# A change to a kernel

A Trainium2 kernel in Tile for eight cores. Each change is traced through the code before it is run; then its result is given, and at the end why.

## The reference

~~~python
import math
import jax, jax.numpy as jnp
from jax import lax
import numpy as np
D_MODEL = 2048
BATCH = 1
SEQ = 256
DEPTH = 2
N_HEADS = 8
N_KV_HEADS = 2
HEAD_DIM = 128
GQA_GROUP = N_HEADS // N_KV_HEADS
ATTN_WIDTH = N_HEADS * HEAD_DIM
KV_WIDTH = N_KV_HEADS * HEAD_DIM
Q_BLOCK = 128
ROPE_THETA = 10000.0
ROPE_PAIRS = HEAD_DIM // 4
N_FOURIER_GROUPS = 8
FOURIER_GROUP_CH = 128
FOURIER_WIDTH = N_FOURIER_GROUPS * FOURIER_GROUP_CH
OFF_Q = 0
OFF_K = OFF_Q + ATTN_WIDTH
OFF_V = OFF_K + KV_WIDTH
OFF_F = OFF_V + KV_WIDTH
OFF_GA = OFF_F + FOURIER_WIDTH
OFF_GF = OFF_GA + D_MODEL
IN_WIDTH = OFF_GF + D_MODEL
D_FF = 5632
CONV_W = 3
N_META = 16
GRID_W = 64
NORM_EPS = 1e-6
kernel_name = "hybrid_gqa_fourier_convffn_encoder"
def _rmsnorm(x, g):
    xf = x.astype(jnp.float32)
    y = xf * lax.rsqrt(jnp.mean(xf * xf, axis=-1, keepdims=True) + NORM_EPS)
    return (y * g.astype(jnp.float32)).astype(x.dtype)
def _rope_half(x, cos, sin):
    x1, x2 = jnp.split(x, 2, axis=-1)
    c = cos[:, None, :]
    s = sin[:, None, :]
    return jnp.concatenate([x1 * c - x2 * s, x1 * s + x2 * c], axis=-1)
def _rope_2d(x, cos_r, sin_r, cos_c, sin_c):
    half = HEAD_DIM // 2
    return jnp.concatenate([_rope_half(x[..., :half], cos_r, sin_r),
                            _rope_half(x[..., half:], cos_c, sin_c)], axis=-1)
def _attend_block(qb, k, v):
    scale = 1.0 / math.sqrt(HEAD_DIM)
    s = jnp.einsum('bqkgd,bskd->bkgqs', qb, k, preferred_element_type=jnp.float32) * scale
    p = jax.nn.softmax(s, axis=-1).astype(v.dtype)
    return jnp.einsum('bkgqs,bskd->bqkgd', p, v)
def _dwconv3_centred(u, w, b):
    up = jnp.pad(u, ((0, 0), (1, 1), (0, 0)))
    return up[:, :-2] * w[0] + up[:, 1:-1] * w[1] + up[:, 2:] * w[2] + b
def setup_float32(seed: int = 0) -> dict:
    key = jax.random.key(0)
    ks = jax.random.split(key, 16)
    f32 = jnp.float32
    n = lambda k, shape, fan_in: jax.random.normal(k, shape, f32) * (fan_in ** -0.5)
    return {
        "x": jax.random.normal(ks[0], (BATCH, SEQ, D_MODEL), f32),
        "meta_tokens": jax.random.normal(ks[1], (N_META, D_MODEL), f32),
        "norm_mix": 1.0 + 0.05 * jax.random.normal(ks[2], (DEPTH, D_MODEL), f32),
        "norm_ffn": 1.0 + 0.05 * jax.random.normal(ks[3], (DEPTH, D_MODEL), f32),
        "w_in": n(ks[4], (DEPTH, D_MODEL, IN_WIDTH), D_MODEL),
        "b_gate": 0.02 * jax.random.normal(ks[5], (DEPTH, 2 * D_MODEL), f32),
        "q_norm": 1.0 + 0.05 * jax.random.normal(ks[6], (DEPTH, HEAD_DIM), f32),
        "k_norm": 1.0 + 0.05 * jax.random.normal(ks[7], (DEPTH, HEAD_DIM), f32),
        "w_attn_br": n(ks[8], (DEPTH, ATTN_WIDTH, D_MODEL), ATTN_WIDTH),
        "w_four": n(ks[9], (DEPTH, FOURIER_WIDTH, D_MODEL), FOURIER_WIDTH),
        "w_out": n(ks[10], (DEPTH, D_MODEL, D_MODEL), D_MODEL),
        "w_up": n(ks[11], (DEPTH, D_MODEL, 2 * D_FF), D_MODEL),
        "w_conv": n(ks[12], (DEPTH, CONV_W, D_FF), CONV_W),
        "b_conv": 0.02 * jax.random.normal(ks[13], (DEPTH, D_FF), f32),
        "w_down": n(ks[14], (DEPTH, D_FF, D_MODEL), D_FF),
    }
def reference_float32(x, meta_tokens, norm_mix, norm_ffn, w_in, b_gate, q_norm, k_norm,
              w_attn_br, w_four, w_out, w_up, w_conv, b_conv, w_down):
    B, n_tok, D = x.shape
    ROWS = n_tok // GRID_W
    L = n_tok + N_META
    n_blocks = n_tok // Q_BLOCK
    f32 = jnp.float32
    rows = jnp.repeat(jnp.arange(ROWS, dtype=f32), GRID_W)
    cols = jnp.tile(jnp.arange(GRID_W, dtype=f32), ROWS)
    zeros_meta = jnp.zeros((N_META,), f32)
    pos_r = jnp.concatenate([zeros_meta, rows])
    pos_c = jnp.concatenate([zeros_meta, cols])
    inv_freq = 1.0 / (ROPE_THETA ** (jnp.arange(ROPE_PAIRS, dtype=f32) / ROPE_PAIRS))
    ang_r = pos_r[:, None] * inv_freq[None, :]
    ang_c = pos_c[:, None] * inv_freq[None, :]
    cos_r, sin_r = jnp.cos(ang_r).astype(x.dtype), jnp.sin(ang_r).astype(x.dtype)
    cos_c, sin_c = jnp.cos(ang_c).astype(x.dtype), jnp.sin(ang_c).astype(x.dtype)
    meta = jnp.broadcast_to(meta_tokens.astype(x.dtype)[None], (B, N_META, D))
    h_stream = jnp.concatenate([meta, x], axis=1)
    for i in range(DEPTH):
        h = _rmsnorm(h_stream, norm_mix[i])
        proj = h @ w_in[i]
        q = proj[..., OFF_Q:OFF_K].reshape(B, L, N_HEADS, HEAD_DIM)
        k = proj[..., OFF_K:OFF_V].reshape(B, L, N_KV_HEADS, HEAD_DIM)
        v = proj[..., OFF_V:OFF_F].reshape(B, L, N_KV_HEADS, HEAD_DIM)
        f = proj[..., OFF_F:OFF_GA]
        gates = proj[..., OFF_GA:] + b_gate[i]
        g_attn = jax.nn.sigmoid(gates[..., :D])
        g_four = jax.nn.sigmoid(gates[..., D:])
        q = _rope_2d(_rmsnorm(q, q_norm[i]), cos_r, sin_r, cos_c, sin_c)
        k = _rope_2d(_rmsnorm(k, k_norm[i]), cos_r, sin_r, cos_c, sin_c)
        q = q.reshape(B, L, N_KV_HEADS, GQA_GROUP, HEAD_DIM)
        o_meta = _attend_block(q[:, :N_META], k, v).reshape(B, N_META, ATTN_WIDTH)
        q_blocks = q[:, N_META:].reshape(B, n_blocks, Q_BLOCK, N_KV_HEADS, GQA_GROUP, HEAD_DIM)
        q_blocks = jnp.moveaxis(q_blocks, 1, 0)
        o_real = lax.map(lambda qb: _attend_block(qb, k, v), q_blocks)
        o_real = jnp.moveaxis(o_real, 0, 1).reshape(B, n_tok, ATTN_WIDTH)
        attn = jnp.concatenate([o_meta, o_real], axis=1)
        a_br = attn @ w_attn_br[i]
        fg = f.reshape(B, L, N_FOURIER_GROUPS, FOURIER_GROUP_CH).astype(jnp.float32)
        fr = jnp.fft.fft2(fg, axes=(1, 3), norm="ortho").real.astype(x.dtype)
        s_br = fr.reshape(B, L, FOURIER_WIDTH) @ w_four[i]
        merged = g_attn * a_br + g_four * s_br
        h_stream = h_stream + merged @ w_out[i]
        h2 = _rmsnorm(h_stream, norm_ffn[i])
        up = h2 @ w_up[i]
        u_gate = _dwconv3_centred(up[..., :D_FF], w_conv[i], b_conv[i])
        u_val = up[..., D_FF:]
        h_stream = h_stream + (jax.nn.silu(u_gate) * u_val) @ w_down[i]
    return h_stream[:, N_META:]
_drawn_inputs = setup_float32
def setup_float32(seed=0):
    import zlib
    import numpy as np
    out = dict(_drawn_inputs(seed))
    spreads = {}
    factors = {'b_gate': 8.0, 'q_norm': 8.0, 'k_norm': 8.0, 'b_conv': 4.121}
    for name, (base, spread) in spreads.items():
        noise = np.random.default_rng([zlib.crc32(name.encode()), seed]).standard_normal(out[name].shape)
        drawn = base * np.exp(spread * noise) if base else spread * noise
        out[name] = __import__('jax').numpy.asarray(drawn.astype(out[name].dtype))
    for name, factor in factors.items():
        out[name] = (out[name] * factor).astype(out[name].dtype)
    return out
def setup_inputs():
    return {k: jnp.asarray(v).astype(jnp.bfloat16) for k, v in setup_float32(0).items()}
def reference(**inputs):
    out = reference_float32(**{k: v.astype(jnp.float32) for k, v in inputs.items()})
    return jax.tree.map(lambda v: v.astype(jnp.bfloat16), out)
~~~

## The kernel

This version passes the check below. Parts that the changes do not touch are left out, as marked.

~~~python
from contextlib import ExitStack
# ... lines 2 to 7 stand in the diff
AF = mybir.ActivationFunctionType
OP = mybir.AluOpType
AX = mybir.AxisListType
E = mybir.EngineType
L = 272
D = 2048
EPS = 1e-6
ALL = ("core_a", "core_b", "hbm")
KT = [(0, 128), (128, 128), (256, 16)]
NMAX = 146
RNG = [
    dict(win=[(0, 146), (146, 272)], mid=[(0, 146), (146, 272)], out=[(0, 145), (145, 272)]),
    dict(win=[(0, 145), (145, 272)], mid=[(15, 145), (145, 272)], out=[(16, 144), (144, 272)]),
]
LOADS_IN_FLIGHT = 3
def input_shard_spec():
    return {
# ... lines 25 to 31 stand in the diff
    }
def _constants():
    rows = np.concatenate([np.zeros(16), np.repeat(np.arange(4), 64)])
# ... lines 35 to 42 left out
    cs = np.concatenate([np.cos(a), np.sin(a)], 1)
# ... lines 44 to 46 left out
    cl = np.zeros((128, 3, 2, L))
# ... lines 48 to 55 left out
    tail = cl[0:16, 2].reshape(16, -1).astype(np.float16)
# ... lines 57 to 59 left out
def kernel(tc, ins, outs):
    nc = tc.nc
    out = outs[0]
    sp, act, dve, pool, pe = nc.sync, nc.scalar, nc.vector, nc.gpsimd, nc.tensor
# ... lines 64 to 66 left out
    tail_d = nc.inline_tensor(tail_np, name="c_tail")
# ... lines 68 to 77 left out
    ):
# ... lines 79 to 81 left out
        def psum(name="b"):
            return pp.tile([128, 512], F32, name=name, tag="b")
        def grid(p, k, n):
            return p[:, 0:k * n].rearrange("p (k n) -> p k n", k=k)
# ... lines 86 to 92 stand in the diff
        vr0 = cp.tile([16, 128], BF, name="vr0")
        xm2 = sta.tile([128, 256], BF, name="xm2")
        act.dma_start(out=vr0[:], in_=ins["norm_mix"][0].rearrange("(k p) -> k p", p=128))
        sp.dma_start(out=xt[:, 0], in_=x[0, 0:128])
        act.dma_start(out=full[:], in_=full_d[:, :])
        act.dma_start(out=xm[:], in_=meta[:, :])
        sp.dma_start(out=xt[:, 1], in_=x[0, 128:256])
        act.dma_start(out=xm2[:], in_=meta[:, :].rearrange("t (c f) -> (t c) f", c=8))
# ... lines 101 to 112 stand in the diff
            loads.append(i)
        def cols(l, name, src, off, n, base=0, flight=LOADS_IN_FLIGHT):
            t = W[name]
# ... lines 116 to 120 left out
        wi, wu, wd = ins["w_in"], ins["w_up"], ins["w_down"]
        def load_in(l):
            first = l == 0
# ... lines 124 to 126 left out
            cols(l, "q", wi, pid * 128, 128, flight=fl)
            if first:
                sp.dma_start(out=rot[:], in_=rot_d[:, :])
            cols(l, "k", wi, (pid // 4) * 128 + 1024, 128, flight=fl)
            cols(l, "v", wi, (pid // 4) * 128 + 1280, 128, flight=fl)
# ... lines 132 to 138 stand in the diff
            cols(l, "wf", ins["w_four"], 0, 256, flight=fl)
            cols(l, "wa", ins["w_attn_br"], 0, 256, flight=fl)
            cols(l, "wo", ins["w_out"], 0, 256, flight=fl)
        def load_up(l, part):
            if part == 0:
                cols(l, "G0", wu, pid * 704, 256)
            else:
                cols(l, "GV", wu, pid * 704 + 256, 448)
# ... lines 147 to 156 stand in the diff
        load_down(0)
# ... lines 158 to 165 stand in the diff
        one32 = cp.tile([128, 128], F32, name="one32")
        epsb = cp.tile([128, 1], F32, name="epsb")
        dummy = cp.tile([128, 1], F32, name="dummy")
        ss = ap.tile([128, 3], F32, name="ss")
        pool.memset(epsb[:], EPS)
        pool.memset(oneb[:], 1.0)
# ... lines 172 to 182 stand in the diff
                pool.dma_start(out=vr1[r:r + 2, :],
                               in_=ins["b_gate"][l, bass.ds(pidp * 256 + 2048 * g, 256)].rearrange("(k p) -> k p", p=128))
# ... lines 185 to 190 left out
        pool.dma_start(out=xo, in_=x[0, :, bass.ds(pidp * 256, 256)].rearrange("(t p) c -> p t c", p=128))
        pool.dma_start(out=xmo, in_=meta[:, bass.ds(pidp * 256, 256)])
        cosT, sinT = rot[:, 0:L], rot[:, L:2 * L]
# ... lines 194 to 211 stand in the diff
                pe.matmul(p[:, (k % 4) * 128:(k % 4 + 1) * 128], xt[:, i, k * 128:(k + 1) * 128], idb[:], start=True,
                          stop=True)
            o = 16 + 128 * i
            if on_dve:
                dve.tensor_tensor(out=h0[:, 4 * kb:4 * kb + 4, o:o + 128], in0=grid(p, 4, 128),
# ... lines 217 to 223 left out
        p = psum("pm")
        for k in range(16):
            pe.matmul(p[:, k * 16:(k + 1) * 16], xm[:, k * 128:(k + 1) * 128], idb[:16, :16], start=True, stop=True)
        dve.tensor_tensor(out=h0[:, :, 0:16], in0=grid(p, 16, 16), in1=g0[:].unsqueeze(2).to_broadcast([128, 16, 16]),
                          op=OP.mult)
# ... lines 229 to 234 stand in the diff
        rp = ap.tile([128, L], F32, name="rp")
        rpi = ap.tile([128, L], F32, name="rpi")
        cc_ = ap.tile([128, L], F32, name="cc_")
# ... lines 238 to 274 left out
        hs = ap.tile([128, 2, L], F32, name="hs")
        gr = ap.tile([128, 2, L], F32, name="gr")
        st_pool.__exit__(None, None, None)
        lp = stack.enter_context(tc.sbuf_pool(name="late", bufs=1, reuse_waits="tile"))
        sets = [[ap.tile([128, 16 * NMAX], BF, name=f"set{i}{j}") for j in range(2)] for i in range(3)]
        ssr = [ap.tile([8, NMAX], F32, name=f"ssr{i}") for i in range(6)]
        AG = "R p f -> S p R f"
        groups = [list(range(8))]
        def slots(t, n, dt=BF, base=0):
            v = t[:] if dt == BF else t[:].bitcast(dt)
            return v[:, base:base + 8 * n].rearrange("p (r f) -> p r f", r=8)
        def f32t(name):
            return lp.tile([128, 2 * NMAX], F32, name=name, tag="f", bufs=6)
        def b16t(name, dt=BF):
            return lp.tile([128, 2 * NMAX], dt, name=name, tag="h", bufs=5)
        def v2(t, n):
            return t[:, 0:2 * n].rearrange("p (k n) -> p k n", k=2)
# ... lines 292 to 303 stand in the diff
        class Exchange:
            def __init__(self, cc):
                self.cc, self.n = cc, 0
            def sem(self):
                self.n += 1
                return self.cc.sems[self.n - 1]
            def send(self, dst, src, pattern=AG, kind="repeat", sem=None):
                s = sem or self.sem()
                self.cc.remote_dma_broadcast_einops(dst, src, remote_sem=s, **{kind: pattern})
                return s, dst
            def wait(self, token, *more):
                self.cc.wait_inc(token[0], 16 * (1 + len(more)), acquire=[token[1]] + [t[1] for t in more])
        def gains(gcol, rng):
            a, b = rng
            for j in range(2):
                pool.tensor_scalar(out=gr[:, j, a:b], in0=rp[:, a:b], scalar1=vec[:, gcol + j:gcol + j + 1], scalar2=None,
                                   op0=OP.mult)
        def norm_send(ex, rng, buf):
            a, b = rng
            n = b - a
            pay = b16t("pay", FH)
            sq = b16t("sq")
            dve.tensor_tensor(out=v2(pay, n), in0=hs[:, :, a:b], in1=gr[:, :, a:b], op=OP.mult)
            act.activation(out=v2(sq, n), in_=hs[:, :, a:b], func=AF.Square)
            s = ex.sem()
            t1 = ex.send(slots(buf, 2 * n, FH), pay[:, 0:2 * n], sem=s)
# ... lines 330 to 336 stand in the diff
            return stats
        def norm_recv(ex, rng, token):
            a, b = rng
            n = b - a
            ex.wait(token[0], token[1])
            p = psum("pss2")
            pe.matmul(p[:, 0:n], one8[:], token[2][:, 0:n], start=True, stop=True)
            done = act.activation(out=rp[:, a:b], in_=p[:, 0:n], func=AF.Abs_reciprocal_sqrt, bias=epsb[:])
            dve.tensor_tensor(out=cc_[:, a:b], in0=rp[:, a:b], in1=rpi[:, a:b], op=OP.mult)
            dve.scalar_tensor_tensor(out=rpi[:, a:b], in0=p[:, 0:n], scalar=EPS, in1=rp[:, a:b], op0=OP.add, op1=OP.mult)
            return done
        def mm16(dst, w, m0, rhs, mw=128):
            for k in range(16):
                pe.matmul(dst, w[:, k, m0:m0 + mw], rhs(k), start=k == 0, stop=k == 15)
        def layer(l, ex, hin, arrive):
            win, mid, outr = RNG[l]["win"], RNG[l]["mid"], RNG[l]["out"]
            def rotary():
                for i in range(2):
                    gq = vec[:, 8 + 2 * i + l:9 + 2 * i + l]
# ... lines 356 to 363 stand in the diff
                a, b = mid[h]
                n = b - a
                if j == 0:
                    gp_[name, h] = psum("pg")
                mm16(grid(gp_[name, h], 2, n)[:, j], W[name], j * 128, lambda k: hin(h, k, a - win[h][0], n))
# ... lines 369 to 378 left out
            def gate(name, h, j):
                gate_mm(name, h, j)
                if j == 1:
                    gate_out(name, h)
            wp_ = {}
            def proj(h, pair, j):
# ... lines 385 to 392 left out
                if j == 1 and pair == "qk":
                    t = f32t("tqk")
                    dve.tensor_tensor(out=v2(t, n), in0=grid(p, 2, n), in1=bc2(cc_, a, b), op=OP.mult)
                    sq = b16t("sqq")
                    act.activation(out=sq[:, 0:2 * n], in_=t[:, 0:2 * n], func=AF.Square)
                    t1 = f32t("t1")
                    pool.tensor_tensor(out=v2(t1, n), in0=v2(t, n), in1=rope[:, 0, :, a:b], op=OP.mult)
                    return t, sq, t1
            def qk_norm(h, state):
                a, b = win[h]
                n = b - a
                t, sq, t1 = state
                pr = psum("pqr")
                pe.matmul(pr[:, 0:2 * n], perm32, t[:, 0:2 * n], start=True, stop=True)
                ps = psum("pqs")
                pe.matmul(ps[:, 0:2 * n], ones128[:], sq[:, 0:2 * n], start=True, stop=True)
                rs = f32t("rsq")
                act.activation(out=rs[:, 0:2 * n], in_=ps[:, 0:2 * n], func=AF.Abs_reciprocal_sqrt, bias=epsb[:])
                t2 = f32t("t2")
# ... lines 412 to 435 stand in the diff
                return ex.send(slots(sets[1][0], L), fr[:, 0:L])
            def scores(h):
                a, b = mid[h]
                qt = [(o, min(128, b - o)) for o in range(a, b, 128)]
# ... lines 440 to 450 stand in the diff
                a, b = mid[h]
# ... lines 452 to 464 stand in the diff
            def values(h, e, base):
# ... lines 466 to 488 stand in the diff
                st = [proj(0, "qk", 1), proj(1, "qk", 1)]
                proj(0, "vf", 0)
                qk_norm(0, st[0])
# ... lines 492 to 540 stand in the diff
                a, b = mid[h]
                n = b - a
                p = psum("psb")
# ... lines 544 to 548 left out
            def branch_a(h, pf_):
                a, b = mid[h]
                n = b - a
                ex.wait(ta[h])
# ... lines 553 to 558 left out
                dve.scalar_tensor_tensor(out=ts[:, 0:2 * n], in0=th["gf", h][:, 0:2 * n], scalar=1.0, in1=pf_[:, 0:2 * n],
                                         op0=OP.add, op1=OP.mult)
                tt = f32t("tt")
                dve.scalar_tensor_tensor(out=tt[:, 0:2 * n], in0=th["ga", h][:, 0:2 * n], scalar=1.0, in1=p[:, 0:2 * n],
                                         op0=OP.add, op1=OP.mult)
                mg = b16t("mg")
                dve.tensor_tensor(out=mg[:, 0:2 * n], in0=tt[:, 0:2 * n], in1=ts[:, 0:2 * n], op=OP.add)
# ... lines 566 to 594 stand in the diff
                return lambda k: tcn[h][0][1][:, k // 2, (k % 2) * n:(k % 2) * n + n]
            def conv(h, i, pn, ys):
                oa, ob = outr[h]
                u = U[i // 2][:pn, i % 2]
                c = lambda t: cw[:pn, 3 * l + t, i:i + 1]
                y = v2(ys, ob - oa)[:pn, i % 2]
# ... lines 601 to 607 stand in the diff
                for j, (w, c) in enumerate(tiles):
                    mm16(grid(p, len(tiles), n)[:, j], W[w], c, pays(h))
                return grid(p, len(tiles), n)
            def up_gate(h, i, between=None):
# ... lines 612 to 628 left out
            def up_val(h, t, *tiles):
                a, b = mid[h]
                n = b - a
                oa, ob = outr[h]
                m = ob - oa
                v = up_mm(h, *tiles)
                k = len(tiles)
# ... lines 636 to 787 stand in the diff
~~~

## The check

Each version is built for the chip and then run in the instruction-level simulator with its race detector on. The run must end, and the outputs must be finite and agree with the reference within bounds. A version can fail by a data race, a semaphore race, a deadlock, NaN or inf, wrong values, a read of memory that it has not written, or a refusal by the build. The simulator fills memory that was never written with NaN and refuses most reads of bytes that still belong to an earlier tile. Tile gives a tile its slot at its first write; tiles of one tag take their slots in the order in which the code first writes them, while other ready work may be reordered; a deadlock over slots is found when the kernel is built. The race detector takes semaphore waits and drains, with what follows from them, as order. Queue order serves between TensorE's matmuls and transposes, except in the row-tile case below; on another engine it does not order a compute instruction's write after an earlier compute instruction's read, whatever the distance. It also counts as data races, when nothing orders them, two engines on one PSUM bank and 32-partition quadrant, reads included; two matmuls from different row tiles of one tiling mode into one bank and quadrant; and two Pool instructions in which different Q7 cores both read or both write the same 16 partitions, the cores being counted from each operand's start partition. A wait on an engine's compute instruction covers its earlier compute instructions. Most reads of SBUF or PSUM bytes last written under another tensor's name are refused, padding included.

## Change 1, to the kernel above

~~~diff
--- before.py
+++ after.py
@@ -2,6 +2,7 @@
 import numpy as np
 import concourse.bass as bass
 from concourse import mybir
+from concourse.masks import make_identity
 BF = mybir.dt.bfloat16
 FH = mybir.dt.float16
 F32 = mybir.dt.float32
@@ -25,7 +26,7 @@
         "w_attn_br": (None, None, ALL),
         "w_four": (None, None, ALL),
         "w_out": (None, None, ALL),
-        "w_down": (None, ALL, None),
+        "w_down": (None, None, ALL),
         "norm_ffn": (None, ALL),
         "w_conv": (None, None, ALL),
         "b_conv": (None, ALL),
@@ -86,7 +87,7 @@
         full = cp.tile([128, 272], F32, name="full")
         rot = cp.tile([128, 2 * L], FH, name="rot")
         dft = cp.tile([128, 256 + 4 * L], FH, name="dft")
-        tail = cp.tile([16, 2 * L], FH, name="tail")
+        tail = cp.tile([128, 2 * L], FH, name="tail")
         xt = sta.tile([128, 2, D], BF, name="xt")
         xm = sta.tile([16, D], BF, name="xm")
         x, meta = ins["x"], ins["meta_tokens"]
@@ -101,12 +102,11 @@
         W = {n: wp.tile([128, k, c], BF, name=n) for n, k, c in (
             ("q", 16, 128), ("k", 16, 128), ("v", 16, 128), ("f", 16, 128), ("gf", 16, 256), ("ga", 16, 256),
             ("wf", 8, 256), ("wa", 8, 256), ("wo", 16, 256), ("G0", 16, 256), ("V0", 16, 256),
-            ("GV", 16, 896), ("d", 6, D))}
+            ("GV", 16, 896), ("d", 48, 256))}
         loads = []
-        gate_on = []
         def load(dst, src, flight=LOADS_IN_FLIGHT):
             i = sp.dma_start(out=dst, in_=src)
-            for dep in ([loads[-flight]] if len(loads) >= flight else []) + gate_on:
+            for dep in [loads[-flight]] if len(loads) >= flight else []:
                 tc.add_manual_dep(i.ins, dep.ins.name,
                                   mybir.DependencyInfo(mybir.DependencyClass.Sync, mybir.DependencyReason.DATA),
                                   reason="loads in flight")
@@ -132,7 +132,7 @@
             cols(l, "f", wi, pid * 128 + 1536, 128, flight=fl)
             if first:
                 sp.dma_start(out=dft[:], in_=dft_d[:, :])
-                sp.dma_start(out=tail[:], in_=tail_d[:, :])
+                sp.dma_start(out=tail[0:16, :], in_=tail_d[:, :])
             else:
                 cols(l, "gf", wi, pid * 256 + 4608, 256, flight=fl)
             cols(l, "ga", wi, pid * 256 + 2560, 256, flight=fl)
@@ -147,10 +147,9 @@
                 cols(l, "GV", wu, pid * 704 + 5632, 448, base=448)
                 cols(l, "V0", wu, pid * 704 + 448 + 5632, 256)
         def load_down(l):
-            for k in range(6):
-                n = 128 if k < 5 else 64
-                for c in range(0, D, 1024):
-                    load(W["d"][:n, k, c:c + 1024], wd[l, k * 128:k * 128 + n, c:c + 1024])
+            for r in range(8):
+                load(W["d"][:, 6 * r:6 * r + 5], wd[l, r * 704:r * 704 + 640].rearrange("(k p) c -> p k c", p=128))
+            load(W["d"][0:64, 5:48:6], wd[l].rearrange("(r x) c -> x r c", r=8)[640:704])
         load_in(0)
         load_up(0, 0)
         load_up(0, 1)
@@ -158,8 +157,7 @@
         id32, perm32 = full[:, 0:128], full[:, 128:256]
         idh = cp.tile([128, 128], FH, name="idh")
         idb = cp.tile([128, 128], BF, name="idb")
-        dve.tensor_copy(out=idb[:], in_=id32)
-        dve.tensor_copy(out=idh[:], in_=id32)
+        make_identity(nc, idb[:])
         oneb = cp.tile([128, 128], BF, name="oneb")
         ones128 = cp.tile([128, 128], BF, name="ones128")
         one8 = cp.tile([8, 128], F32, name="one8")
@@ -172,11 +170,12 @@
         pool.memset(ones128[:], 1.0 / 128)
         pool.memset(one8[:], 1.0 / 2048)
         pool.memset(one32[:], 1.0)
+        pool.memset(tail[:], 0.0)
         vr1 = cp.tile([18, 128], BF, name="vr1")
         vr2 = cp.tile([88, 64], BF, name="vr2")
-        AC = [ap.tile([128, 6, NMAX], BF, name=f"ac{i}") for i in range(2)]
-        xo = AC[0][:].rearrange("p k n -> p (k n)")[:, 0:512].rearrange("p (t c) -> p t c", t=2)
-        xmo = AC[1][:].rearrange("p k n -> p (k n)")[0:16, 0:256]
+        AC = [ap.tile([128, 6 * NMAX], BF, name=f"ac{i}") for i in range(2)]
+        xo = AC[0][:, 0:512].rearrange("p (t c) -> p t c", t=2)
+        xmo = AC[1][0:16, 0:256]
         for l in range(2):
             for g in range(2):
                 r = 4 * l + 2 * g
@@ -194,18 +193,17 @@
         cs = dft[:, 0:256]
         cl2 = dft[:, 256:].rearrange("p (t s n) -> p t s n", t=2, s=2)
         cl3 = tail[:].rearrange("p (s n) -> p s n", s=2)
-        cl = lambda i, s, n: cl2[:n, i, s] if i < 2 else cl3[:n, s]
+        cl = lambda i, s: cl2[:, i, s] if i < 2 else cl3[:, s]
         def preload(func):
             act.activation(out=dummy[:], in_=epsb[:], func=func)
         g0 = cp.tile([128, 16], F32, name="g0")
         psv = psum("psv")
         pe.matmul(psv[:, 0:16], vr0[:], idb[0:16, 0:16], start=True, stop=True)
         dve.tensor_copy(out=g0[:], in_=psv[:, 0:16])
+        dve.tensor_copy(out=idh[:], in_=idb[:])
         h0 = ap.tile([128, 16, L], FH, name="h0")
         junk = [sta.tile([128, D], BF, name=f"junk{i}") for i in range(2)]
         preload(AF.Square)
-        dve.scalar_tensor_tensor(out=junk[0][:], in0=xt[:, 0], scalar=1.0, in1=xt[:, 0], op0=OP.mult, op1=OP.mult,
-                                 accum_out=ss[:, 0:1])
         def turn(i, kb, on_dve):
             p = psum("pt")
             for k in range(4 * kb, 4 * kb + 4):
@@ -229,6 +227,8 @@
         for kb in range(4):
             turn(1, kb, kb > 0)
         XT = [(xt[:, 0], 128, 16, 0), (xt[:, 1], 128, 144, 1), (xm, 16, 0, 2)]
+        dve.scalar_tensor_tensor(out=junk[0][:], in0=xt[:, 0], scalar=1.0, in1=xt[:, 0], op0=OP.mult, op1=OP.mult,
+                                 accum_out=ss[:, 0:1])
         act.activation(out=junk[1][:], in_=xt[:, 1], func=AF.Square, accum_out=ss[:, 1:2])
         act.activation(out=junk[1][:, 0:256], in_=xm2[:], func=AF.Square, accum_out=ss[:, 2:3])
         preload(AF.Abs_reciprocal_sqrt)
@@ -292,12 +292,23 @@
         def bc2(t, a, b):
             return t[:, a:b].unsqueeze(1).to_broadcast([128, 2, b - a])
         U = [lp.tile([128, 2, L + 2], FH, name=f"U{i}") for i in range(3)]
-        def clear():
-            pool.memset(W["d"][64:128, 5], 0.0)
-            for i in range(2):
-                pool.memset(AC[i][64:128, 5], 0.0)
-            for i in range(3):
-                pool.memset(U[i][:], 0.0)
+        qk = lp.tile([128, 2, 384], FH, name="qk")
+        vf = lp.tile([128, 2, 384], BF, name="vf")
+        A = lp.tile([128, 3, 256], BF, name="A")
+        V = lp.tile([128, 3, 128], BF, name="V")
+        es_ = [lp.tile([128, 3, NMAX], FH, name=f"e{i}") for i in range(2)]
+        def clear(late):
+            if late:
+                pool.memset(W["d"][64:128, 5:48:6], 0.0)
+                for i in range(2):
+                    pool.memset(AC[i][64:128, 5 * 126:], 0.0)
+                for i in range(3):
+                    pool.memset(U[i][:], 0.0)
+            else:
+                pool.memset(qk[:, :, L:384], 0.0)
+                pool.memset(vf[:, :, L:384], 0.0)
+                for i in range(2):
+                    pool.memset(es_[i][:, 2], 0.0)
         vb = lp.tile([128, 6, L], BF, name="vb")
         rope = lp.tile([128, 2, 2, L], FH, name="rope")
         rt = [gr[:, i, 0:256] for i in range(2)]
@@ -330,7 +341,7 @@
             def stats(sbuf):
                 p = psum("pss")
                 for j in range(2):
-                    pe.matmul(p[0:1, 0:n], oneb[:, 0:1], v2(sq, n)[:, j], start=j == 0, stop=j == 1)
+                    pe.matmul(p[:, 0:n], oneb[:], v2(sq, n)[:, j], start=j == 0, stop=j == 1)
                 st = lp.tile([1, NMAX], F32, name="st", tag="st", bufs=2)
                 dve.tensor_copy(out=st[:, 0:n], in_=p[0:1, 0:n])
                 return t1, ex.send(sbuf[:, 0:n], st[:, 0:n], "R p f -> S (R p) f", sem=s), sbuf
@@ -356,8 +367,6 @@
                     pool.tensor_scalar(out=rope[:, 0, i], in0=cosT, scalar1=gq, scalar2=None, op0=OP.mult)
                     pool.tensor_scalar(out=rope[:, 1, i], in0=sinT, scalar1=gp[:, 2 * i + l:2 * i + l + 1], scalar2=None,
                                        op0=OP.mult)
-            qk = lp.tile([128, 2, L], FH, name="qk", tag="qk", bufs=1)
-            vf = lp.tile([128, 2, L], BF, name="vf", tag="vf", bufs=1)
             qf, kf = qk[:, 0], qk[:, 1]
             th, gp_ = {}, {}
             def gate_mm(name, h, j):
@@ -412,24 +421,22 @@
                 dve.tensor_tensor(out=v2(t2, n), in0=grid(pr, 2, n), in1=rope[:, 1, :, a:b], op=OP.mult)
                 dve.tensor_tensor(out=t2[:, 0:2 * n], in0=t1[:, 0:2 * n], in1=t2[:, 0:2 * n], op=OP.add)
                 dve.tensor_tensor(out=qk[:, :, a:b], in0=v2(t2, n), in1=v2(rs, n), op=OP.mult)
-            A = lp.tile([128, 3, 256], BF, name="A", tag="A", bufs=1)
-            V = lp.tile([128, 3, 128], BF, name="V", tag="V", bufs=1)
             def token_major():
                 pa = [psum("pa0"), psum("pa1")]
-                for i, (o, n) in enumerate(KT):
-                    pe.matmul(pa[i // 2][:n, (i % 2) * 256:(i % 2) * 256 + 256], vf[:, 1, o:o + n], cs, start=True, stop=True)
+                for i in range(3):
+                    pe.matmul(pa[i // 2][:, (i % 2) * 256:(i % 2) * 256 + 256], vf[:, 1, i * 128:(i + 1) * 128], cs, start=True,
+                              stop=True)
                 act.copy(out=A[:, 0:2].rearrange("p t c -> p (t c)"), in_=pa[0][:, 0:512])
-                act.copy(out=A[:16, 2], in_=pa[1][:16, 0:256])
+                act.copy(out=A[:, 2], in_=pa[1][:, 0:256])
                 pv = psum("pv")
-                for i, (o, n) in enumerate(KT):
-                    pe.matmul(pv[:n, i * 128:(i + 1) * 128], vf[:, 0, o:o + n], idb[:], start=True, stop=True)
-                act.copy(out=V[:, 0:2].rearrange("p t c -> p (t c)"), in_=pv[:, 0:256])
-                act.copy(out=V[:16, 2], in_=pv[:16, 256:384])
+                for i in range(3):
+                    pe.matmul(pv[:, i * 128:(i + 1) * 128], vf[:, 0, i * 128:(i + 1) * 128], idb[:], start=True, stop=True)
+                act.copy(out=V[:].rearrange("p t c -> p (t c)"), in_=pv[:, 0:384])
             def fourier():
                 pf = psum("pf")
-                for i, (o, n) in enumerate(KT):
+                for i in range(3):
                     for s in range(2):
-                        pe.matmul(pf[:, 0:L], A[:n, i, s * 128:(s + 1) * 128], cl(i, s, n), start=(i == 0 and s == 0),
+                        pe.matmul(pf[:, 0:L], A[:, i, s * 128:(s + 1) * 128], cl(i, s), start=(i == 0 and s == 0),
                                   stop=(i == 2 and s == 1))
                 fr = b16t("fr")
                 act.copy(out=fr[:, 0:L], in_=pf[:, 0:L])
@@ -440,11 +447,11 @@
                 dg = []
                 for o, m in qt:
                     p = psum("ps")
-                    pe.matmul(p[:m, 0:L], qf[:, o:o + m], kf, start=True, stop=True)
+                    pe.matmul(p[:, 0:L], qf[:, o:o + 128], kf[:, 0:L], start=True, stop=True)
                     mx = lp.tile([128, 1], F32, name="mx", tag="mx", bufs=4)
-                    dve.tensor_reduce(out=mx[:m], in_=p[:m, 0:L], axis=AX.X, op=OP.max)
+                    dve.tensor_reduce(out=mx[:], in_=p[:, 0:L], axis=AX.X, op=OP.max)
                     d = lp.tile([128, 128], FH, name="dgh", tag="dgh", bufs=4)
-                    dve.tensor_scalar(out=d[:m, :m], in0=idh[:m, :m], scalar1=mx[:m], scalar2=-1.0, op0=OP.mult, op1=OP.mult)
+                    dve.tensor_scalar(out=d[:, :m], in0=idh[:, :m], scalar1=mx[:], scalar2=-1.0, op0=OP.mult, op1=OP.mult)
                     dg.append(d)
                 return qt, dg
             def weights_T(h, state):
@@ -452,13 +459,12 @@
                 n = b - a
                 qt, dg = state
                 p01, p2 = psum("pst"), psum("pst2")
-                e = lp.tile([128, 3, NMAX], FH, name="e", tag="e", bufs=2)
-                for i, (o, m) in enumerate(KT):
-                    dst = grid(p01, 2, n)[:, i] if i < 2 else p2[:m, 0:n]
-                    pe.matmul(dst, kf[:, o:o + m], qf[:, a:b], start=True, stop=False)
+                e = es_[h]
+                for i in range(3):
+                    dst = grid(p01, 2, n)[:, i] if i < 2 else p2[:, 0:n]
+                    pe.matmul(dst, kf[:, i * 128:(i + 1) * 128], qf[:, a:b], start=True, stop=False)
                     for (o2, m2), d in zip(qt, dg):
-                        pe.matmul(dst[:, o2 - a:o2 - a + m2], oneb[:m2, :m], d[:m2, :m2], start=False,
-                                  stop=o2 == qt[-1][0])
+                        pe.matmul(dst[:, o2 - a:o2 - a + m2], oneb[:], d[:, :m2], start=False, stop=o2 == qt[-1][0])
                 act.activation(out=e[:, 0:2, 0:n], in_=grid(p01, 2, n), func=AF.Exp)
                 act.activation(out=e[:16, 2, 0:n], in_=p2[:16, 0:n], func=AF.Exp)
                 return e
@@ -466,23 +472,29 @@
                 a, b = mid[h]
                 n = b - a
                 po = psum("po")
-                for i, (o, m) in enumerate(KT):
-                    pe.matmul(grid(po, 2, n)[:, 1], oneb[:m, :], e[:m, i, 0:n], start=i == 0, stop=i == 2)
-                for i, (o, m) in enumerate(KT):
-                    pe.matmul(grid(po, 2, n)[:, 0], V[:m, i], e[:m, i, 0:n], start=i == 0, stop=i == 2)
+                for i in range(3):
+                    pe.matmul(grid(po, 2, n)[:, 1], oneb[:], e[:, i, 0:n], start=i == 0, stop=i == 2)
+                for i in range(3):
+                    pe.matmul(grid(po, 2, n)[:, 0], V[:, i], e[:, i, 0:n], start=i == 0, stop=i == 2)
                 rc = f32t("rc")
                 dve.reciprocal(out=rc[:, 0:n], in_=grid(po, 2, n)[:, 1])
                 at = b16t("at")
                 dve.tensor_tensor(out=at[:, 0:n], in0=grid(po, 2, n)[:, 0], in1=rc[:, 0:n], op=OP.mult)
                 return ex.send(slots(sets[1][1], n, base=base), at[:, 0:n])
+            units = lambda *gh: [(g, h, j) for g, h in gh for j in range(2)]
+            def fills(k):
+                for _ in range(min(k, len(fill))):
+                    gate(*fill.pop(0))
             if l == 0:
-                g00 = gate_mm("gf", 0, 0), gate_mm("gf", 0, 1)
+                gate_mm("gf", 0, 0)
+                gate_mm("gf", 0, 1)
                 first_scale()
                 gate_out("gf", 0)
                 gate("gf", 1, 0)
+                gate("gf", 1, 1)
                 rotated_gains()
                 rotary()
-                gate("gf", 1, 1)
+                clear(False)
                 preload(AF.Abs_reciprocal_sqrt)
                 proj(0, "qk", 0)
                 proj(1, "qk", 0)
@@ -492,49 +504,42 @@
                 proj(1, "vf", 0)
                 qk_norm(1, st[1])
                 preload(AF.Exp)
-                clear()
+                clear(True)
                 small_late()
                 proj(0, "vf", 1)
                 proj(1, "vf", 1)
-                fill = [("ga", h, j) for h in range(2) for j in range(2)]
+                fill = units(("ga", 0), ("ga", 1))
+                plan = (0, 1, 0, 1, 1, 1)
             else:
                 rotary()
                 arrive[0]()
                 proj(0, "qk", 0)
                 s0 = proj(0, "qk", 1)
+                arrive[1]()
                 proj(0, "vf", 0)
                 qk_norm(0, s0)
                 proj(0, "vf", 1)
-                arrive[1]()
-                preload(AF.Tanh)
-                gate("gf", 0, 0)
+                fill = units(("gf", 0), ("ga", 0), ("gf", 1), ("ga", 1))
+                gate_mm(*fill.pop(0))
                 arrive[2]()
-                gate("gf", 0, 1)
-                gate("ga", 0, 0)
-                gate("ga", 0, 1)
-                preload(AF.Abs_reciprocal_sqrt)
-                gate_on.append(arrive[3]())
-                load_up(1, 1)
                 proj(1, "qk", 0)
                 s1 = proj(1, "qk", 1)
                 proj(1, "vf", 0)
+                proj(1, "vf", 1)
                 qk_norm(1, s1)
                 preload(AF.Exp)
-                proj(1, "vf", 1)
-                fill = [(g, 1, j) for g in ("gf", "ga") for j in range(2)]
+                plan = (1, 1, 1, 1, 2, 1)
             token_major()
-            if l == 1:
-                gate(*fill.pop(0))
+            fills(plan[0])
             sc = [scores(0), scores(1)]
             tf = fourier()
             es = [weights_T(0, sc[0]), weights_T(1, sc[1])]
-            gate(*fill.pop(0))
+            fills(plan[1])
             n0 = mid[0][1] - mid[0][0]
             ta = [values(0, es[0], 0)]
-            if len(fill) > 2:
-                gate(*fill.pop(0))
+            fills(plan[2])
             ta.append(values(1, es[1], 8 * n0))
-            gate(*fill.pop(0))
+            fills(plan[3])
             ex.wait(tf)
             ts_ = {}
             def branch_f(h):
@@ -566,29 +571,25 @@
                 return ex.send(slots(sets[2][h], 2 * n), mg[:, 0:2 * n])
             pf0 = branch_f(0)
             tb = [branch_a(0, pf0)]
+            gains(12 + 2 * l, mid[0])
             pf1 = branch_f(1)
-            while fill:
-                gate(*fill.pop(0))
+            fills(plan[4])
+            def wo(h):
+                a, b = mid[h]
+                n = b - a
+                ex.wait(tb[h])
+                p = psum("pwo")
+                for j in range(2):
+                    mm16(grid(p, 2, n)[:, j], W["wo"], j * 128, lambda k: tb[h][1][:, k // 2, (k % 2) * n:(k % 2) * n + n])
+                dve.scalar_tensor_tensor(out=hs[:, :, a:b], in0=grid(p, 2, n), scalar=0.5, in1=hs[:, :, a:b],
+                                         op0=OP.mult, op1=OP.add)
+                return norm_send(ex, mid[h], sets[0][h])
+            c0 = wo(0)
+            fills(8)
             preload(AF.Abs_reciprocal_sqrt)
+            tcn = [c0(ssr[2 * l])]
             tb.append(branch_a(1, pf1))
-            for h in range(2):
-                gains(12 + 2 * l, mid[h])
-            def wo(h, j, p):
-                a, b = mid[h]
-                n = b - a
-                if j == 0:
-                    ex.wait(tb[h])
-                mm16(grid(p, 2, n)[:, j], W["wo"], j * 128, lambda k: tb[h][1][:, k // 2, (k % 2) * n:(k % 2) * n + n])
-                if j == 1:
-                    dve.scalar_tensor_tensor(out=hs[:, :, a:b], in0=grid(p, 2, n), scalar=0.5, in1=hs[:, :, a:b],
-                                             op0=OP.mult, op1=OP.add)
-                    return norm_send(ex, mid[h], sets[0][h])
-            p0, p1 = psum("pwo"), psum("pwo")
-            wo(0, 0, p0)
-            c0 = wo(0, 1, p0)
-            wo(1, 0, p1)
-            tcn = [c0(ssr[2 * l])]
-            c1 = wo(1, 1, p1)
+            gains(12 + 2 * l, mid[1])
             def pays(h):
                 a, b = mid[h]
                 n = b - a
@@ -601,7 +602,9 @@
                 act.activation(out=y, in_=u[:, oa + 1:ob + 1], func=AF.Identity, scale=c(1), bias=cw[:pn, 6 + l, i:i + 1])
                 dve.scalar_tensor_tensor(out=y, in0=u[:, oa:ob], scalar=c(0), in1=y, op0=OP.mult, op1=OP.add)
                 dve.scalar_tensor_tensor(out=y, in0=u[:, oa + 2:ob + 2], scalar=c(2), in1=y, op0=OP.mult, op1=OP.add)
-            zs = {}
+            zs, acs = {}, {}
+            hb = h0[:].bitcast(BF).rearrange("p k n -> p (k n)")
+            abuf = [[sets[1][0][:], sets[1][1][:], sets[2][0][:]], [sets[2][1][:], hb[:, 0:2176], hb[:, 2176:4352]]]
             def up_mm(h, *tiles):
                 n = mid[h][1] - mid[h][0]
                 p = psum("pup")
@@ -636,152 +639,105 @@
                 for lo, d0, t0 in ((0, 64, t), (64, 0, t + 1)):
                     dve.tensor_tensor(out=vb[d0:d0 + 64, t0:t0 + k, a:b], in0=v[lo:lo + 64],
                                       in1=cc_[lo:lo + 64, a:b].unsqueeze(1).to_broadcast([64, k, n]), op=OP.mult)
+                ac = AC[h][:, t * m:(t + 2) * m]
+                a2 = ac.rearrange("p (k n) -> p k n", k=2)
                 if k == 2:
-                    dve.tensor_tensor(out=AC[h][:, t:t + 2, 0:m], in0=v2(zs[h, t // 2], m), in1=vb[:, t:t + 2, oa:ob], op=OP.mult)
+                    dve.tensor_tensor(out=a2, in0=v2(zs[h, t // 2], m), in1=vb[:, t:t + 2, oa:ob], op=OP.mult)
                 else:
-                    for c, pn in ((t, 128), (t + 1, 64)):
-                        dve.tensor_tensor(out=AC[h][:pn, c, 0:m], in0=v2(zs[h, c // 2], m)[:pn, c % 2], in1=vb[:pn, c, oa:ob],
+                    for c, pn in ((0, 128), (1, 64)):
+                        dve.tensor_tensor(out=a2[:pn, c], in0=v2(zs[h, t // 2], m)[:pn, c], in1=vb[:pn, t + c, oa:ob],
                                           op=OP.mult)
-            def up_front(h, between=None):
+                if t == 0:
+                    acs[h] = (ex.sem(), [])
+                dst = abuf[h][t // 2][:, 0:16 * m].rearrange("p (r f) -> p r f", r=8)
+                acs[h][1].append(ex.send(dst, ac, sem=acs[h][0]))
+            def second_wo():
+                c1.append(wo(1))
+            def second_stats():
+                tcn.append(c1[0](ssr[2 * l + 1]))
+            def up(h, *between):
                 up_gate(h, 0)
-                if between:
-                    between()
                 up_gate(h, 1)
+                for f in between[0:1]:
+                    f()
                 up_gate(h, 2)
+                for f in between[1:2]:
+                    f()
                 up_val(h, 0, ("GV", 512), ("GV", 640))
-            def up_back(h):
                 up_val(h, 2, ("GV", 768), ("V0", 0))
                 up_val(h, 4, ("V0", 128))
-            def late_stats():
-                tcn.append(c1(ssr[2 * l + 1]))
-            def down(h, groups_, pay, first=False):
-                a, b = outr[h]
-                n = b - a
-                def mm(dst, S, j, ks):
-                    m0 = S * 256 + j * 128
-                    for k in ks:
-                        pe.matmul(dst, W["d"][:, k, m0:m0 + 128], AC[h][:, k, 0:n], start=k == 0, stop=k == 5)
-                def evac(S, j0, j1, p):
-                    dst = pay[:, (S * 2 + j0) * n:(S * 2 + j1) * n]
-                    if S % 2:
-                        act.copy(out=dst, in_=p[:, 0:(j1 - j0) * n])
-                    else:
-                        dve.tensor_copy(out=dst, in_=p[:, 0:(j1 - j0) * n])
-                groups_ = list(groups_)
-                if first:
-                    ps = {(S, j): psum("pd") for S in groups_[:2] for j in range(2)}
-                    for ks in ((0, 1, 2, 3), (4, 5)):
-                        for (S, j), p in ps.items():
-                            mm(p[:, 0:n], S, j, ks)
-                    for (S, j), p in ps.items():
-                        evac(S, j, j + 1, p)
-                    groups_ = groups_[2:]
-                for S in groups_:
-                    p = psum("pd")
-                    for j in range(2):
-                        mm(grid(p, 2, n)[:, j], S, j, range(6))
-                    evac(S, 0, 2, p)
-            def down_send(h, pay):
-                n = outr[h][1] - outr[h][0]
-                return ex.send(slots(sets[1][h], 2 * n), pay[:, 0:16 * n].rearrange("p (s f) -> p s f", s=8),
-                               "R p S f -> S p R f", "rearrange")
-            def down_sum(h, token):
-                a, b = outr[h]
-                n = b - a
-                ex.wait(token)
-                p = psum("psd")
-                for R in range(8):
-                    pe.matmul(p[:, 0:2 * n], idb[:], token[1][:, R, :], start=R == 0, stop=R == 7)
-                dve.tensor_tensor(out=hs[:, :, a:b], in0=grid(p, 2, n), in1=hs[:, :, a:b], op=OP.add)
-                return norm_send(ex, (a, b), sets[0][h])
-            pay_all = h0[:].bitcast(BF).rearrange("p k n -> p (k n)")
-            nd0 = outr[0][1] - outr[0][0]
-            pay0, pay1 = pay_all[:, 0:16 * nd0], pay_all[:, 16 * nd0:16 * L]
-            norm_recv(ex, mid[0], tcn[0])
-            preload(AF.Silu)
-            up_front(0, between=late_stats)
-            up_back(0)
-            preload(AF.Abs_reciprocal_sqrt)
-            done = norm_recv(ex, mid[1], tcn[1])
-            if l == 1:
-                gate_on[:] = [done]
-                load_down(1)
-            preload(AF.Silu)
-            up_front(1)
-            if l == 0:
-                for h in range(2):
-                    gains(16, outr[h])
-                down(0, list(range(8)), pay0)
-                t0 = down_send(0, pay0)
-                up_back(1)
-                preload(AF.Abs_reciprocal_sqrt)
-                down(1, [0, 1, 2, 3], pay1, first=True)
-                e0 = down_sum(0, t0)
-                down(1, [4, 5], pay1)
-                tk = [e0(ssr[4])]
-                down(1, [6, 7], pay1)
-                t1 = down_send(1, pay1)
-                return tk, lambda: down_sum(1, t1)
             def residual(h):
                 a, b = outr[h]
                 p = psum("prt")
                 for j in range(2):
                     pe.matmul(p[:, j * 128:(j + 1) * 128], hs[:, j, a:b], id32, start=True, stop=True)
                 dve.tensor_copy(out=rt[h], in_=p[:, 0:256])
-            def down_t(h, c0_, cn, pay):
-                per = 512 // cn
-                for s0_ in range(0, 8, per):
-                    p = psum("pdt")
-                    for k in range(6):
-                        rhs = W["d"][:, k].rearrange("p (s c) -> p s c", s=8)[:, s0_:s0_ + per, c0_:c0_ + cn]
-                        pe.matmul(grid(p, per, cn), AC[h][:, k, 0:128], rhs, start=k == 0, stop=k == 5)
-                    dst = pay[:, s0_ * cn:(s0_ + per) * cn]
-                    if (s0_ // per) % 2:
-                        act.copy(out=dst, in_=p[:, 0:per * cn])
-                    else:
-                        dve.tensor_copy(out=dst, in_=p[:, 0:per * cn])
-            def send_t(dst, pay, cn):
-                return ex.send(dst, pay.rearrange("p (s f) -> p s f", s=8), "R p S f -> S p R f", "rearrange")
-            def sum_t(h, c0_, cn, token, dst):
+            c1 = []
+            norm_recv(ex, mid[0], tcn[0])
+            preload(AF.Silu)
+            up(0, second_wo, second_stats)
+            preload(AF.Abs_reciprocal_sqrt)
+            norm_recv(ex, mid[1], tcn[1])
+            preload(AF.Silu)
+            if l == 1:
+                for h in range(2):
+                    residual(h)
+            else:
+                for h in range(2):
+                    gains(16, outr[h])
+            up(1)
+            preload(AF.Abs_reciprocal_sqrt)
+            def hidden(h, R, t):
+                m = outr[h][1] - outr[h][0]
+                return acs[h][1][t // 2][1][:, R, (t % 2) * m:(t % 2) * m + m]
+            KS = [(R, t) for t0 in (0, 2, 4) for R in range(8) for t in (t0, t0 + 1)]
+            if l == 0:
+                tk = []
+                for h, (a, b) in enumerate(outr):
+                    n = b - a
+                    ex.wait(*acs[h][1])
+                    p = psum("pd")
+                    for j in range(2):
+                        for i, (R, t) in enumerate(KS):
+                            pe.matmul(grid(p, 2, n)[:, j], W["d"][:, 6 * R + t, j * 128:(j + 1) * 128], hidden(h, R, t),
+                                      start=i == 0, stop=i == 47)
+                        if h == 1 and j == 0:
+                            tk.append(e0(ssr[4]))
+                    dve.tensor_tensor(out=hs[:, :, a:b], in0=grid(p, 2, n), in1=hs[:, :, a:b], op=OP.add)
+                    e0 = norm_send(ex, (a, b), sets[0][h])
+                return tk, e0
+            def down_t(h, c, cn, dst):
+                p = psum("pdt")
+                for i, (R, t) in enumerate(KS):
+                    pe.matmul(p[:, 0:cn], hidden(h, R, t), W["d"][:, 6 * R + t, c:c + cn], start=i == 0, stop=i == 47)
+                ot = b16t("ot")
+                dve.tensor_tensor(out=ot[:, 0:cn], in0=p[:, 0:cn], in1=rt[h][:, c:c + cn], op=OP.add)
+                return ex.send(dst, ot[:, 0:cn])
+            def store(h, c, cn, token):
                 ex.wait(token)
-                p = psum("pst_")
-                for R in range(8):
-                    pe.matmul(p[:, 0:cn], idb[:], token[1][:, R, :], start=R == 0, stop=R == 7)
-                ot = lp.tile([128, 256], BF, name="ot", tag="ot", bufs=2)
-                dve.tensor_tensor(out=ot[:, 0:cn], in0=p[:, 0:cn], in1=rt[h][:, c0_:c0_ + cn], op=OP.add)
-                return ex.send(dst, ot[:, 0:cn])
-            def store(h, c0_, cn, token):
-                ex.wait(token)
-                sp.dma_start(out=out[0, h * 128:(h + 1) * 128, :].rearrange("p (r c) -> p r c", r=8)[:, :, c0_:c0_ + cn],
+                sp.dma_start(out=out[0, h * 128:(h + 1) * 128, :].rearrange("p (r c) -> p r c", r=8)[:, :, c:c + cn],
                              in_=token[1])
-            residual(0)
-            residual(1)
-            down_t(0, 0, 256, pay_all[:, 0:2048])
-            t0 = send_t(slots(sets[1][0], 256), pay_all[:, 0:2048], 256)
-            up_back(1)
-            down_t(1, 0, 128, pay_all[:, 2048:3072])
-            t1 = send_t(slots(sets[1][1], 128), pay_all[:, 2048:3072], 128)
-            o0 = sum_t(0, 0, 256, t0, slots(sets[2][0], 256))
-            down_t(1, 128, 128, pay_all[:, 3072:4096])
-            t2 = send_t(slots(sets[1][1], 128, base=1024), pay_all[:, 3072:4096], 128)
+            ex.wait(*acs[0][1])
+            o0 = down_t(0, 0, 256, slots(sets[0][0], 256))
+            ex.wait(*acs[1][1])
+            o1 = down_t(1, 0, 128, slots(sets[0][1], 128))
             store(0, 0, 256, o0)
-            o1 = sum_t(1, 0, 128, t1, slots(sets[2][1], 128))
-            o2 = sum_t(1, 128, 128, t2, slots(sets[2][1], 128, base=1024))
+            o2 = down_t(1, 128, 128, slots(sets[0][1], 128, base=1024))
             store(1, 0, 128, o1)
             store(1, 128, 128, o2)
-        shared = [t[:] for i in range(3) for t in sets[i]] + [t[:] for t in ssr]
+        shared = [t[:] for i in range(3) for t in sets[i]] + [t[:] for t in ssr] + [h0[:]]
         with tc.collective(replica_groups=groups, shared_outs=shared, sems=26) as cc:
             ex = Exchange(cc)
             w0 = RNG[0]["win"]
             tk, last = layer(0, ex, lambda h, k, o, n: h0[:, k, w0[h][0] + o:w0[h][0] + o + n], None)
             load_in(1)
             load_up(1, 0)
+            load_up(1, 1)
+            load_down(1)
             def hin(h, k, o, n):
                 w = RNG[1]["win"][h][1] - RNG[1]["win"][h][0]
                 return tk[h][0][1][:, k // 2, (k % 2) * w + o:(k % 2) * w + o + n]
-            st = []
             arrive = [lambda: norm_recv(ex, RNG[1]["win"][0], tk[0]),
-                      lambda: st.append(last()),
-                      lambda: tk.append(st[0](ssr[5])),
+                      lambda: tk.append(last(ssr[5])),
                       lambda: norm_recv(ex, RNG[1]["win"][1], tk[1])]
             layer(1, ex, hin, arrive)
~~~

### Trace

1. Hunks in order.
 - Import `make_identity`; `w_down` becomes column-sharded; `tail` grows to 128 partitions.
 - `W["d"]` goes from `[6, D]` to `[48, 256]`; `gate_on` is dropped.
 - `load_in` sends the DMA to `tail[0:16, :]`; `load_down` has nine loads.
 - `idb` comes from `make_identity`, `idh` from `idb`; `pool.memset(tail[:], 0.0)` is added; `AC` becomes flat.
 - `cl` loses its row limit; the `junk[0]` square moves later.
 - `qk`, `vf`, `A`, `V`, `es_` become fixed tiles with zeroed pads; `clear` is split.
 - `stats` uses full `oneb`; attention and Fourier matmuls use 128-row tiles.
 - Gate fills follow `plan`; `wo` is undivided.
 - Hidden activations are exchanged into `sets` and `h0` through `abuf`; `down` sums 48 tiles; `ot` uses tag "h".
 - `h0` is shared; `arrive` has three entries.

2. `W["d"]` space: 6*2048*2 = 24576 bytes before and 48*256*2 = 24576 after. For r=0 the load fills tiles 0..4 with rows 0..639, r=3 tiles 18..22 with rows 2112..2751, r=7 tiles 42..46 with rows 4928..5567. The last load has shape `[64, 8, 256]` on tiles 5, 11, ..., 47, rows 640..703 of each 704. `pool.memset(W["d"][64:128, 5:48:6], 0.0)` zeroes the other half once, and `load_down(1)` never touches it. The shapes agree.

3. `qk` pad: `qk[:, :, L:384]` is zeroed by `clear(False)` before the projections. Largest query read: layer 0 h=1, o=146, `qf[:, 146:274]`; layer 1 has 143:271 and 145:273. All lie inside 384. Is `mx` finite on rows past m? Each such row is a real query or a zero column, so it is finite, and `idh[:, :m]` is zero there. Keys 272..383 score zero, and exp is stored only in `e[:16, 2, 0:n]`; the remaining rows keep the zeros from `es_[i][:, 2]`. `V` and `A` rows 16..127 of tile 2 come from zero columns of `vf`. No NaN enters here.

4. `tail`: who writes it, and in what order? `load_in(0)` runs `sp.dma_start(out=tail[0:16, :], in_=tail_d[:, :])`. That call stands ahead of `id32, perm32 = ...`. Later, beside the constants, stands `pool.memset(tail[:], 0.0)`. The memset covers rows 0..15 as well.
 Tile keeps a write-after-write dependency in code order, so the memset waits for the DMA and then overwrites it. It is ordered, so there is no race. The DMA sits under `if first`, and `load_in(1)` does not repeat it. From then on `tail` is zero in all 128 rows.

5. Consumer: `cl3 = tail[:].rearrange("p (s n) -> p s n", s=2)` and `cl = lambda i, s: ... cl3[:, s]` for i=2. In `fourier`, i=0 and i=1 use `dft`; at i=2, s=0 and s=1, the right operand is zero. `tail = cl[0:16, 2]...` holds the transform rows of tokens 256..271, so their share vanishes from `pf` in both layers, on every core. The bytes were written under the name `tail`, so the read is accepted and finite.
 Size: 16 of 272 tokens are lost, so the Fourier result is off by about sqrt(16/272) = 0.24 of its own scale. It passes `w_four`, a gate and `w_out` twice. A rough estimate is several percent of the residual stream.

6. Does anything fail earlier? Semaphores, layer 0: fr 1, at 2, mg 2, mid norms 2, hidden 2, out norms 2 = 11. Layer 1: 1+2+2+2+2+3 = 12. Total 23 of `sems=26`. Each hidden wait is 16*3 = 48 for three sends under one semaphore, the form `wait` already gives.

7. Overwrites by remote cores. `abuf[0]` takes `sets[1][0]`, `sets[1][1]`, `sets[2][0]`. The first two were read by the branches; `second_wo` waits for `tb[1]` from every core before `up_val(h, 0, ...)`, and that payload follows the reads. `sets[2][0]` was read by `wo(0)`, covered by `norm_recv(ex, mid[0], tcn[0])`. `sets[2][1]` is covered by `norm_recv(ex, mid[1], tcn[1])`.
 `h0` in layer 0 is last read by ("ga", 1, 1), in `fills(8)` ahead of `branch_a(1, pf1)`, so `tb[1]` covers it too. Sizes: 16*145 = 2320 of 2336; in `h0` 16*127 = 2032 and 16*128 = 2048 of 2176.

8. Does layer 1's `norm_send` to `sets[0][0]` hit unread `tk[0]`? The units for h=0 end with ("ga", 0, 1) at `plan[2]`, before `branch_a(0)`; `wo(0)` waits for `tb[0]`. For h=1 the last unit precedes `branch_a(1)`. The final sends into `sets[0]` follow the waits on `acs`. Closed.

9. `AC` pad: the memset starts at 5*126 = 630, below 5m = 725, 635 and 640. In layer 1 h=0, columns 640..724 of rows 64..127 hold layer 0 data, since chunk 4 then spanned 580..724. Those rows meet the zeroed rows of `W["d"]`, and the values are finite, so they add nothing.

10. PSUM slots: in layer 1 `gate_mm(*fill.pop(0))` holds a bank across pss2, two projections, pqr, pqs, pa0, pa1, pv, eight tiles. Slots come from a free pool and those tiles release without the gate, so no cycle follows. `arrive` indices 0..2 match its three entries, and `e0` is taken for `ssr[4]` before it is rebound.

11. Ranking: the single certain fault is the zeroed `tail`, the same on every schedule, ordered and finite. The build and the run should complete, with outputs missing the last sixteen tokens' Fourier share. The exact bounds are not printed, yet the estimated error is far above bf16 rounding. The forecast is wrong values.

Verdict before the run: it gives wrong values (chance of passing: 5 in 100).

### Result

The version gave wrong values.

~~~text
AssertionError: relative error 2.380440e-01 > 2e-2
assert 0.23804395858485353 < 0.02
~~~

## Trying a fix

Steps 4 and 5 found this fault: the relative error 2.380440e-01 against 2e-2 follows from `pool.memset(tail[:], 0.0)` standing after the table's DMA. One repair is to zero the padding before rows 0..15 arrive. Zeroing at the allocation does so and keeps the 128-row operand.

~~~diff
--- before.py
+++ after.py
@@ -89,4 +89,5 @@
         dft = cp.tile([128, 256 + 4 * L], FH, name="dft")
         tail = cp.tile([128, 2 * L], FH, name="tail")
+        pool.memset(tail[:], 0.0)
         xt = sta.tile([128, 2, D], BF, name="xt")
         xm = sta.tile([16, D], BF, name="xm")
@@ -171,5 +172,4 @@
         pool.memset(one8[:], 1.0 / 2048)
         pool.memset(one32[:], 1.0)
-        pool.memset(tail[:], 0.0)
         vr1 = cp.tile([18, 128], BF, name="vr1")
         vr2 = cp.tile([88, 64], BF, name="vr2")
~~~

The overlapping writes now run as memset, then DMA, so rows 0..15 hold the transform and rows 16..127 hold zero. No tile, semaphore or byte of space is added; the DMA only gains a wait on Pool. The other late memsets touch rows or columns that no earlier load fills. The remaining risk is a second numerical fault hidden by this error, perhaps in the 48-tile down sum, whose indices agree on recount. Chance of passing: 88 in 100.

The patched version passed the check.

The pass confirms steps 4 and 5: with the load landing last, the outputs meet the bound. It does not show how the error divides between the layers, and the patched version was not run on a chip. The patch cures the fault and keeps the whole change. The table's DMA now waits for a Pool memset. Any place ahead of `load_in(0)` would serve.

## Why change 1 failed

The deciding rule is Tile's: it tracks write-after-write dependencies in the order in which the code writes the instructions. The order is kept faithfully, so neither the race detector nor the NaN fill objects.

Before the change nothing wrote `tail` after its load, and `cl3[:n, s]` read only the 16 loaded rows.

The code settles that a chip would be harmed: the same ordered zeroing would run there.

The trace in hindsight. The forecast was right, by the real cause. Step 4 decided it, and step 5 followed the zeros to `pf`.

One estimate looks low: step 5's "several percent of the residual stream", where the message reports a relative error of 23.8 percent. The trace marked it as rough, and the comparison's measure is not printed, so the two figures need not be of the same quantity.

Recounted and holding: 24576 bytes for `W["d"]`, 11 + 12 = 23 of 26 semaphores, 16*3 = 48, 2320 of 2336, 2032 and 2048 of 2176, 630 below 725, 635 and 640.

Step 7 is loose on `second_wo`. The wait there is only declared: it holds this core's later accesses to the buffer of `tb[1]`, and for h=0 the payload of `up_val(h, 0, ...)` does not touch that buffer. That payload follows because its matmuls stand behind those of `wo(1)` on TensorE as long as the schedule keeps the written order.

Step 10 rests partly on the PSUM pool's size and on projection lines, both left out. The patched version keeps all those places and passed, so the doubts of steps 6 to 10 are settled for the simulator.

To carry over. When a change widens a tile and adds a memset to zero its padding, check that the memset stands in the code before the load of the real rows or leaves those rows out; Tile orders the two writes as written and reports nothing.
